# A change to a kernel

A Trainium2 kernel in raw Bass. Each change is traced through the code before it is run; then its result is given, and at the end why.

## The inputs

From the reference program:

~~~python
D_MODEL = 1024
BATCH = 1
SEQ = 512
DEPTH = 1
CHUNK = 64
POOL_WIDTH = 512
POOL_WINDOWS = (2, 4, 8, 16)
POOL_GROUPS = len(POOL_WINDOWS)
POOL_GROUP_DIM = POOL_WIDTH // POOL_GROUPS
MLSTM_WIDTH = 1024
MLSTM_HEADS = 4
MLSTM_HEAD_DIM = MLSTM_WIDTH // MLSTM_HEADS
CONV_WIDTH = 4
N_BRANCHES = 2
SPLITS = (POOL_WIDTH,
          POOL_WIDTH + MLSTM_WIDTH,
          POOL_WIDTH + 2 * MLSTM_WIDTH,
          POOL_WIDTH + 3 * MLSTM_WIDTH,
          POOL_WIDTH + 3 * MLSTM_WIDTH + 2 * MLSTM_HEADS)
IN_COLS = SPLITS[-1] + N_BRANCHES * D_MODEL
N_EXPERTS = 32
TOP_K = 4
D_FF = D_MODEL
SWIGLU_ALPHA = 1.702
SWIGLU_LIMIT = 7.0
EXPERT_BLOCK = 128
LN_EPS = 1e-5
DEEPNORM_ALPHA = (2.0 * DEPTH) ** 0.25
DEEPNORM_BETA = (8.0 * DEPTH) ** -0.25
kernel_name = 'hybrid_pool_mlstm_moe_encoder'
~~~

The reference program's inputs, by name, type and shape:

~~~text
x: float32 [1, 512, 1024]
ln0_g: float32 [1024]
ln0_b: float32 [1024]
w_in: float32 [1, 1024, 5640]
conv_w: float32 [1, 4, 1024]
conv_b: float32 [1, 1024]
w_q: float32 [1, 4, 256, 256]
w_k: float32 [1, 4, 256, 256]
b_if: float32 [1, 8]
mh_gain: float32 [1, 1024]
w_pool: float32 [1, 4, 128, 128]
b_pool: float32 [1, 512]
ls_pool: float32 [1, 512]
w_branch_pool: float32 [1, 512, 1024]
w_branch_mlstm: float32 [1, 1024, 1024]
w_out: float32 [1, 1024, 1024]
ln1_g: float32 [1, 1024]
ln1_b: float32 [1, 1024]
w_router: float32 [1, 1024, 32]
b_router: float32 [1, 32]
w_e1: float32 [1, 32, 1024, 2048]
b_e1: float32 [1, 32, 2048]
w_e2: float32 [1, 32, 1024, 1024]
b_e2: float32 [1, 32, 1024]
ln2_g: float32 [1, 1024]
ln2_b: float32 [1, 1024]
~~~

## The kernel

This version passes the check below. Parts that the changes do not touch are left out, as marked.

~~~python
from contextlib import ExitStack
import concourse.bass as bass
from concourse import mybir
F32 = mybir.dt.float32
U32 = mybir.dt.uint32
I32 = mybir.dt.int32
ALU = mybir.AluOpType
ACT = mybir.ActivationFunctionType
X_AXIS = mybir.AxisListType.X
P = 128
BANK = 512
def build_program(nc, A, out):
    _, S, D = A["x"].shape
    NT = S // P
    KD = D // P
    _, TAPS, MW = A["conv_w"].shape
    _, H, DH, _ = A["w_q"].shape
    _, PG, PGD, _ = A["w_pool"].shape
    PW = PG * PGD
    _, _, E = A["w_router"].shape
    FF = A["w_e2"].shape[2]
    KF = FF // P
    MC = MW // P
    CHANNEL_ROWS = (TAPS + 2) * MC + 2 * PG
    EC = DH // P
    TOPK = 4
    LN_EPS = 1e-5
    DEEP_ALPHA = 2.0 ** 0.25
    GLU_ALPHA = 1.702
    GLU_LIMIT = 7.0
    COL_P, COL_U, COL_V, COL_O = 0, PW, PW + MW, PW + 2 * MW
    COL_IF = PW + 3 * MW
    COL_G = COL_IF + 2 * H
    PANEL = 2 * P
    RING = 4
    WINDOWS = [2 ** (g + 1) for g in range(PG)]
    PAD = WINDOWS[-1]
    CPAD = TAPS - 1
    UST = S + CPAD + 1
    PST = S + PAD
    VW = DH + 1
    W_COLS = NT * S - P * NT * (NT - 1) // 2
    CAP = P
    ROUNDS = S // CAP
    N_ITER = ROUNDS * E
    NO_TOKEN = 1 << 20
    CG = 4
    TB = P // CG
    NB = CAP // TB
    HW_ = 2 * FF // CG
    YW = D // CG
    assert DH == PANEL and HW_ == BANK and NT == 4 and KD == 8
    w_in = A["w_in"][0]
    w_in_k = w_in.rearrange("(k p) n -> p k n", p=P)
    x_rows = A["x"][0]
    out_rows = out[0]
    x1_dram = nc.dram_tensor("x1_rows", (S, D), F32, kind="Internal").ap()
    y_dram = nc.dram_tensor("expert_rows", (S, TOPK, D), F32, kind="Internal").ap()
    y_quarters = y_dram.rearrange("t k (g n) -> (t k g) n", g=CG)
    with ExitStack() as ctx:
        def sb(name, cols, dt=F32, parts=P):
            return ctx.enter_context(nc.sbuf_tensor(name, [parts, cols], dt))
        def sem(name):
            return ctx.enter_context(nc.semaphore(name))
        X0 = sb("X0", NT * D)
        gain = sb("ln_gain", D)
        bias = sb("ln_bias", D)
        W1_COLS, W2_COLS = KD * 2 * FF, KF * D
        XT_AT = D
        B1_AT = XT_AT + KD * CAP
        B2_AT = B1_AT + 2 * FF
        HID_AT = B2_AT + D
        HID_COLS = NB * HW_ // 2
        Y_AT = HID_AT + 5 * HID_COLS
        REST_COLS = max(Y_AT + NB * YW, RING * KD * PANEL + MC * S)
        big = sb("big", W1_COLS + W2_COLS + P)
        rest = sb("rest", REST_COLS)
        gate_area = sb("gate_area", KD * S)
        P1 = sb("P1", NT * S)
        hn = sb("hn", NT * DH)
        ident = sb("ident", P)
        tri = sb("tri", P)
        tri_strict = sb("tri_strict", P)
        ones = sb("ones", BANK)
        head_sel = sb("head_sel", H * P)
        chan_rows = sb("chan_rows", P)
        chan = sb("chan", 64)
        gate_b = sb("gate_b", 2)
        m_line = sb("m_line", S)
        cols = sb("gate_cols", NT * 2 * H)
        wif = sb("w_if", KD * 2 * H)
        inv_cnt = sb("inv_cnt", PAD)
        stat = sb("stat", 96)
        wr = sb("w_router_sb", KD * E)
        br = sb("b_router_sb", E)
        top = sb("top", NT * 8)
        topi = sb("topi", NT * 8, U32)
        topf = sb("topf", NT * TOPK)
        gatew = sb("gatew", NT * TOPK)
        gsum = sb("gsum", 2 * NT)
# ... lines 101 to 110 left out
        blocks = m_line[:, 0:ROUNDS * E].bitcast(I32)
        def cut(t, at, *shape):
            n = 1
            for s in shape:
                n *= s
            v = t[:, at:at + n]
            if len(shape) == 2:
                return v.rearrange("p (a b) -> p a b", a=shape[0])
            if len(shape) == 3:
                return v.rearrange("p (a b c) -> p a b c", a=shape[0], b=shape[1])
            return v
        U_AT = KD * S
        V_AT = U_AT + MC * UST
        MIX_AT = V_AT + NT * H * VW
        P_AT = MIX_AT + PG * S
        Q_AT = P_AT + PG * PST
        K_AT = Q_AT + EC * S
        QK_AT = Q_AT + PG * S
        TMP_AT = QK_AT + 2 * H * EC * DH
        SIG_O_AT = TMP_AT + W_COLS
        assert SIG_O_AT + S <= W1_COLS + W2_COLS + P and P_AT + KD * D <= TMP_AT
        UC_AT = RING * KD * PANEL
        MERGE_ROWS = 2 * KD + PG + MC
        X0v = cut(X0, 0, NT, D)
        h0T = cut(big, 0, KD, S)
        uT = cut(big, U_AT, MC, UST)
        hnT = uT
        v_sb = cut(big, V_AT, NT, H, VW)
# ... lines 139 to 141 left out
        pool_w = cut(big, Q_AT, PG, S)
        qT = cut(big, Q_AT, EC, S)
        kT = cut(big, K_AT, EC, S)
        wqk = cut(big, QK_AT, 2 * H, EC, DH)
        wtmp = cut(big, TMP_AT, W_COLS)
        wout = cut(big, P_AT, KD, D)
        sig = cut(big, TMP_AT, 2, 2 * BANK)
        sig_o = [gate_area[:, MERGE_ROWS * P:MERGE_ROWS * P + S], big[:, SIG_O_AT:SIG_O_AT + S]]
        ring = cut(rest, 0, RING, KD, PANEL)
        ucT = cut(rest, UC_AT, MC, S)
        mergedT = ucT
        merge_w = [cut(gate_area, 0, MERGE_ROWS, P), cut(rest, 0, MERGE_ROWS, P)]
        x1T = [cut(rest, HID_AT + KD * P * b, KD, P) for b in range(2)]
        Pm = [P0, cut(P1, 0, NT, S)]
        hnv = cut(hn, 0, NT, DH)
        m_row = m_line[0:H, :]
        tile_stats = cut(stat, 0, NT, 16)
        var_all, rstd_all, newton_all = (tile_stats[:, :, c:c + 1] for c in (13, 14, 15))
        SLOTS_AT = N_ITER + 2
        FLOAT_AT = SLOTS_AT + NB * N_ITER
        SPREAD_AT = FLOAT_AT + N_ITER
        IOTA_AT = SPREAD_AT + NB * P
# ... lines 164 to 172 left out
        F_AT = 32
# ... lines 174 to 191 left out
        aT = cut(rest, HID_AT + 4 * HID_COLS, NB, 2, P)
        yS = cut(rest, Y_AT, NB, YW)
        gate_diag = place_oh
        yg = big[:, 0:NT * TOPK * D].rearrange("p (i k n) -> p i k n", i=NT, k=TOPK)
        ps = ctx.enter_context(nc.psum_tensor("ps", [P, 8, BANK], F32))
        x_landed = [sem(f"x_landed{i}") for i in range(NT)]
        ln_landed = sem("ln_landed")
        small_landed = sem("small_landed")
        wif_landed = sem("wif_landed")
        wpool_landed = sem("wpool_landed")
        wqk_landed = sem("wqk_landed")
        wout_landed = sem("wout_landed")
        router_landed = sem("router_landed")
        ring_landed = [sem(f"ring_landed{i}") for i in range(RING)]
        merge_landed = [sem(f"merge_landed{i}") for i in range(2)]
        pool_step = sem("pool_step")
        pool_mark = sem("pool_mark")
        consts_made = sem("consts_made")
        pads_made = sem("pads_made")
        dve_step = sem("dve_step")
        act_step = sem("act_step")
        h0_ready = sem("h0_ready")
        var_ready = sem("var_ready")
        rstd_ready = sem("rstd_ready")
        h0_tr = sem("h0_tr")
        h0T_ready = sem("h0T_ready")
        chan_tr = sem("chan_tr")
        chan_ready = sem("chan_ready")
        if_done = sem("if_done")
# ... lines 221 to 225 left out
        gemm_done = sem("gemm_done")
# ... lines 227 to 300 left out
        PANELS = ([("v", COL_V + PANEL * n, n) for n in range(H)]
# ... lines 302 to 304 left out
        V_ORDER = [NT * (h0 + h) + i for h0 in range(0, H, 2) for i in range(NT) for h in range(2)]
# ... lines 306 to 312 left out
        at = {what: n for n, what in enumerate(order)}
        PANEL_LAST = ([("v", NT * n + NT - 1) for n in range(H)] + [("p", 2 * n + 1) for n in range(PW // PANEL)]
                      + [("u", 2 * n + 1) for n in range(MW // PANEL)] + [("o", 2 * n + 1) for n in range(MW // PANEL)])
        S_AT = [(2, 0), (3, 0), (4, 0), (4, 256)]
        NORM0, NORM_H = 0, NT
        NORM1 = NORM_H + H
        NORM2 = NORM1 + NT
        W_AT = [S * j - P * j * (j - 1) // 2 for j in range(NT)]
        block = ctx.enter_context(nc.Block())
        @block.sync
        def _(sp):
            for i in range(NT):
                sp.dma_start(X0v[:, i, :], x_rows[P * i:P * (i + 1), :]).then_inc(x_landed[i], 16)
                if i == 0:
                    sp.dma_start(gain[:], A["ln0_g"].rearrange("(a d) -> a d", a=1).broadcast_to([P, D])).then_inc(ln_landed, 16)
                    sp.dma_start(bias[:], A["ln0_b"].rearrange("(a d) -> a d", a=1).broadcast_to([P, D])).then_inc(ln_landed, 16)
            for n, (_, c0, _) in enumerate(PANELS):
                if n >= RING:
                    sp.wait_ge(gemm_done, at[PANEL_LAST[n - RING]] + 1)
                sp.dma_start(ring[:, n % RING], w_in_k[:, :, c0:c0 + PANEL]).then_inc(ring_landed[n % RING], 16)
                if n == 1:
                    sp.dma_start(chan_rows[0:TAPS * MC, :], A["conv_w"][0].rearrange("t (c p) -> (t c) p", p=P)).then_inc(small_landed, 16)
                    r0 = TAPS * MC
                    for name, n in (("conv_b", MC), ("mh_gain", MC), ("b_pool", PG), ("ls_pool", PG)):
                        sp.dma_start(chan_rows[r0:r0 + n, :], A[name][0].rearrange("(c p) -> c p", p=P)).then_inc(small_landed, 16)
                        r0 += n
                    for j in range(2):
                        sp.dma_start(gate_b[F_AT * j:F_AT * j + H, j:j + 1], A["b_if"][0, H * j:H * (j + 1)].rearrange("(h a) -> h a", a=1)).then_inc(small_landed, 16)
                    sp.dma_start(wrv, A["w_router"][0].rearrange("(k p) e -> p k e", p=P)).then_inc(router_landed, 16)
                    sp.dma_start(br[:], A["b_router"][0:1, :].broadcast_to([P, E])).then_inc(router_landed, 16)
                    sp.dma_start(cut(wif, 0, KD, 2 * H), w_in_k[:, :, COL_IF:COL_IF + 2 * H]).then_inc(wif_landed, 16)
                if n == 3:
                    sp.wait_ge(h0_ready, NT)
                    sp.dma_start(gain[:], A["ln1_g"].broadcast_to([P, D])).then_inc(ln1_landed, 16)
                    sp.dma_start(bias[:], A["ln1_b"].broadcast_to([P, D])).then_inc(ln1_landed, 16)
                if n == 5:
                    sp.dma_start(cut(wpool, 0, PG, PGD), A["w_pool"][0].rearrange("g c d -> c g d")).then_inc(wpool_landed, 16)
                if n == 7:
                    for h in range(H):
                        for j, name in enumerate(("w_q", "w_k")):
                            sp.dma_start(wqk[:, 2 * h + j], A[name][0, h].rearrange("(c p) e -> p c e", p=P)).then_inc(wqk_landed, 16)
            w_bp = A["w_branch_pool"][0].rearrange("(k p) n -> p k n", p=P)
            w_bm = A["w_branch_mlstm"][0].rearrange("(k p) n -> p k n", p=P)
            for m in range(KD):
# ... lines 357 to 359 left out
                if m == 1:
                    sp.wait_ge(gemm_done, at[("o", MC - 1)] + 1)
                if m >= 2:
                    sp.wait_ge(y_done, m - 1)
# ... lines 364 to 370 left out
                if m == 1:
                    sp.wait_ge(gemm_done, len(order))
                    sp.dma_start(wout, A["w_out"][0].rearrange("(k p) n -> p k n", p=P)).then_inc(wout_landed, 16)
            sp.wait_ge(merged_ready, KD)
            def load_w1(it, e, first=False):
                for k in range(KD):
                    if not first:
                        sp.wait_ge(w1_used, KD * it - KD + k + 1)
                    elif k == KD - 1:
                        sp.wait_ge(wo_done, 2 * NT)
                    sp.dma_start(W1[:, k, :], A["w_e1"][0, e, P * k:P * (k + 1), :]).then_inc(w1_landed[k], 16)
            def load_w2(it, e, first=False):
                for k in range(KF // 2):
                    if not first:
                        sp.wait_ge(w2_used, (KF // 2) * it - KF // 2 + k + 1)
                    sp.dma_start(W2[:, k], A["w_e2"][0, e, 2 * P * k:2 * P * (k + 1), :].rearrange("(a p) n -> p a n", p=P)).then_inc(w2_landed[k], 16)
# ... lines 387 to 395 left out
            for i in range(NT):
                sp.wait_ge(out_ready, i + 1)
                sp.dma_start(out_rows[P * i:P * (i + 1), :], X0v[:, i, :]).then_inc(out_stored, 16)
            sp.wait_ge(out_stored, 16 * NT)
        @block.gpsimd
        def _(pool):
            n_step = [0]
            def step(ins):
                n_step[0] += 1
                ins.then_inc(pool_step, 1)
                pool.wait_ge(pool_step, n_step[0])
# ... lines 407 to 411 left out
            nc.gpsimd.memset(pT[:, :, 0:PAD], 0.0).then_inc(pads_made, 1)
            nc.gpsimd.memset(v_sb[:, :, :, DH:VW], 1.0).then_inc(pads_made, 1)
            step(nc.gpsimd.memset(tri[:], 1.0))
            step(nc.gpsimd.memset(tri_strict[:], 1.0))
# ... lines 416 to 430 left out
            for g in range(PG):
# ... lines 432 to 444 left out
                step(nc.gpsimd.tensor_scalar(pool_w[:, g, w:S], pool_w[:, g, w:S], 1.0 / w, None, ALU.mult))
                nc.gpsimd.tensor_tensor(pool_w[:, g, :], pool_w[:, g, :], pT[:, g, PAD:PST], ALU.subtract).then_inc(pooled_ready, 1)
            pool.wait_ge(pv_done, H * NT)
            step(nc.gpsimd.iota(iota_row, pattern=[[1, P]], base=0, channel_multiplier=0, allow_small_or_imprecise_dtypes=True))
# ... lines 449 to 453 left out
            pool.wait_ge(wo_done, 2 * NT)
            nc.gpsimd.memset(rest[:, B1_AT:HID_AT], 0.0).then_inc(bias_zeroed, 1)
            step(nc.gpsimd.memset(xg, 0.0))
            pool.wait_ge(x1_stored, 16 * NT)
            pool.wait_ge(tables_ready, 1)
            def own_wait():
                pool.sem_inc(pool_mark, 1)
            def gather(it, first=False):
                if not first:
                    pool.wait_ge(x_tr, it)
                    own_wait()
                nc.gpsimd.tensor_copy(idx[:], idx_table[:, bass.ds(it, 1)]).then_inc(idx_ready, 1)
                pool.wait_ge(idx_ready, it + 1)
                own_wait()
                pool.indirect_dma_start(out=xg, out_offset=None, in_=x1_dram,
                                        in_offset=bass.IndirectOffsetOnAxis(ap=idx[:, 0:1], axis=0),
                                        bounds_check=S - 1, oob_is_err=False).then_inc(xg_landed, 16)
            def scatter(it):
                pool.wait_ge(y_ready, it + 1)
                own_wait()
                nc.gpsimd.tensor_copy(slot[:], slot_table[:, bass.ds(it * NB - NB, NB)]).then_inc(slot_ready, 1)
                pool.wait_ge(slot_ready, it)
                own_wait()
                for b in range(NB):
                    pool.indirect_dma_start(out=y_quarters, out_offset=bass.IndirectOffsetOnAxis(ap=slot[:, b:b + 1], axis=0),
                                            in_=yS[:, b, :], in_offset=None,
                                            bounds_check=S * TOPK * CG - 1, oob_is_err=False).then_inc(y_stored, 16)
# ... lines 481 to 491 left out
            for i in range(NT):
                pool.wait_ge(yg_landed[i], 16)
                row = yg[:, i, TOPK - 1, :]
                step(nc.gpsimd.tensor_scalar(row, row, gatew[:, TOPK * i + TOPK - 1:TOPK * (i + 1)], None, ALU.mult))
                nc.gpsimd.tensor_tensor(X0v[:, i, :], X0v[:, i, :], row, ALU.add).then_inc(fourth_added, 1)
        @block.scalar
        def _(act):
            n_step = [0]
            def step(ins):
                n_step[0] += 1
                ins.then_inc(act_step, 1)
                act.wait_ge(act_step, n_step[0])
            def rstd(n):
                s0 = 16 * (n % 4)
                act.wait_ge(var_ready, n + 1)
                step(act.activation(stat[:, s0 + 14:s0 + 15], stat[:, s0 + 13:s0 + 14], ACT.Ln))
                act.activation(stat[:, s0 + 14:s0 + 15], stat[:, s0 + 14:s0 + 15], ACT.Exp, scale=-0.5).then_inc(rstd_ready, 1)
            def take(what, dst, func=ACT.Copy, scale=1.0):
                n = at[what]
                act.wait_ge(gemm_done, n + 1)
                act.activation(dst, ps[:, n % 2, 0:dst_cols(dst)], func, scale=scale).then_inc(gemm_out, 1)
            def dst_cols(dst):
                return dst.shape[-1]
            def take_h0T(i):
                act.wait_ge(h0_tr, i + 1)
                b = 4 + 2 * (i % 2)
                act.activation(h0T[:, :, P * i:P * (i + 1)], ps[:, b:b + 2, :].rearrange("p b (c t) -> p (b c) t", t=P), ACT.Copy).then_inc(h0T_ready, 1)
            def take_v(n):
                take(("v", V_ORDER[n]), v_sb[:, V_ORDER[n] % NT, V_ORDER[n] // NT, 0:DH])
            rstd(NORM0)
            take_h0T(0)
            rstd(NORM0 + 1)
            act.wait_ge(pads_made, 3)
            for i in range(NT):
                take_v(2 * i)
                if i + 1 < NT:
                    if i + 2 < NT:
                        rstd(NORM0 + i + 2)
                    take_h0T(i + 1)
                else:
                    act.wait_ge(chan_tr, 1)
                    act.activation(chan[:, 0:CHANNEL_ROWS], ps[:, 3, 0:CHANNEL_ROWS], ACT.Copy).then_inc(chan_ready, 1)
                take_v(2 * i + 1)
            for n in range(2 * NT, H * NT):
                take_v(n)
            act.wait_ge(if_done, 2)
            act.wait_ge(small_landed, 16 * 7)
            step(act.activation(t0_row, ps[F_AT:F_AT + H, 3, :], ACT.Abs, bias=gate_b[F_AT:F_AT + H, 1:2]))
            step(act.activation(t0_row, t0_row, ACT.Exp, scale=-1.0))
            act.activation(t0_row, t0_row, ACT.Ln, bias=1.0).then_inc(log_ready, 1)
            for g in range(PG):
                take(("p", g), pT[:, g, PAD:PST])
            act.wait_ge(tot_ready, 1)
            act.activation(em_row, em_row, ACT.Exp, scale=-1.0).then_inc(em_ready, 1)
            def silu(c):
                act.wait_ge(conv_ready, c + 1)
                act.activation(ucT[:, c, :], ucT[:, c, :], ACT.Silu).then_inc(silu_ready, 1)
# ... lines 549 to 553 left out
            def head_qk(h):
                for e in range(EC):
                    take(("qk", 2 * EC * h + e), qT[:, e, :], scale=float(DH) ** -0.5)
                for e in range(EC):
                    take(("qk", 2 * EC * h + EC + e), kT[:, e, :])
            def head_exp(h):
                for j in range(NT):
                    act.wait_ge(arg_ready, NT * h + j + 1)
                    w = wtmp[:, W_AT[j]:W_AT[j] + S - P * j]
                    act.activation(w, w, ACT.Exp, scale=-1.0).then_inc(w_ready, 1)
            def take_tr(h):
                for c in range(EC):
                    take(("tr", EC * h + c), hnT[:, EC * h + c, 0:S])
# ... lines 567 to 570 left out
            for h in range(H):
# ... lines 572 to 581 left out
                step(act.activation(rstd_all, var_all, ACT.Ln))
                act.activation(rstd_all, rstd_all, ACT.Exp, scale=-0.5).then_inc(rstd_ready, 1)
            take_tr(H - 1)
            for m in range(KD):
# ... lines 586 to 606 left out
            def take_xT(it1):
                act.wait_ge(x_tr, it1)
                act.activation(xT.rearrange("p c b t -> p c t b"), ps[:, 6:8, :].rearrange("p a (c t b) -> p (a c) t b", t=TB, b=NB), ACT.Copy).then_inc(xT_ready, 1)
            def take_actT(it):
                act.wait_ge(act_tr, it)
                act.activation(rest[:, HID_AT + 4 * HID_COLS:Y_AT], ps[:, 6:8, :].rearrange("p b t -> p (b t)"), ACT.Copy).then_inc(actT_ready, 1)
            def glu_sigmoid(it1):
                act.wait_ge(glu_ready, it1)
                act.activation(sS, gS, ACT.Sigmoid, scale=GLU_ALPHA).then_inc(sig_ready, 1)
            def load_b1(e):
                act.dma_start(b1_raw[0:P:TB, :],
                              A["b_e1"][0, bass.ds(e, 1), :].rearrange("a (g n) -> (a g) n", g=CG)).then_inc(b1_landed, 16)
            def load_b2(e):
                act.dma_start(b2_raw[0:P:TB, :],
                              A["b_e2"][0, bass.ds(e, 1), :].rearrange("a (g n) -> (a g) n", g=CG)).then_inc(b2_landed, 16)
# ... lines 622 to 629 left out
            act.wait_ge(x1_stored, 16 * NT)
            act.activation(X0[:], X0[:], ACT.Copy, scale=DEEP_ALPHA).then_inc(x1_scaled, 1)
            with act.Fori(1, n_it) as it:
                take_actT(it)
# ... lines 634 to 648 left out
        def _(dve):
            n_step = [0]
            def step(ins):
                n_step[0] += 1
                ins.then_inc(dve_step, 1)
                dve.wait_ge(dve_step, n_step[0])
            n_norm = [0]
            def piece_statistics(n, a, src):
                s0 = 16 * (n % 4)
                step(nc.vector.bn_stats(stat[:, s0 + 6 * a:s0 + 6 * a + 6], src))
            def close_statistics(n, pieces):
                s0 = 16 * (n % 4)
                step(nc.vector.bn_aggr(stat[:, s0 + 12:s0 + 14], stat[:, s0:s0 + 6 * pieces]))
                nc.vector.tensor_scalar(stat[:, s0 + 13:s0 + 14], stat[:, s0 + 13:s0 + 14], LN_EPS, None, ALU.add).then_inc(var_ready, 1)
            def statistics(n, src, width):
                pieces = max(1, width // BANK)
                w = width // pieces
                for a in range(pieces):
                    piece_statistics(n, a, src[:, w * a:w * (a + 1)])
                close_statistics(n, pieces)
            def newton(n):
                s0 = 16 * (n % 4)
                var, y, q = stat[:, s0 + 13:s0 + 14], stat[:, s0 + 14:s0 + 15], stat[:, s0 + 15:s0 + 16]
                dve.wait_ge(rstd_ready, n + 1)
                step(nc.vector.scalar_tensor_tensor(out=q, in0=y, scalar=var, in1=y, op0=ALU.mult, op1=ALU.mult))
                step(nc.vector.tensor_scalar(q, q, -0.5, 1.5, ALU.mult, ALU.add))
                step(nc.vector.tensor_tensor(y, y, q, ALU.mult))
                return y
            def layer_norm_center(n, t):
                s0 = 16 * (n % 4)
                step(nc.vector.scalar_tensor_tensor(out=t, in0=t, scalar=stat[:, s0 + 12:s0 + 13], in1=gain[:], op0=ALU.subtract, op1=ALU.mult))
            def layer_norm_scale(n, t, done):
                y = newton(n)
                nc.vector.scalar_tensor_tensor(out=t, in0=t, scalar=y, in1=bias[:], op0=ALU.mult, op1=ALU.add).then_inc(done, 1)
            for i in range(NT):
                dve.wait_ge(x_landed[i], 16)
                t = X0v[:, i, :]
                statistics(NORM0 + i, t, D)
                if i == 0:
                    dve.wait_ge(ln_landed, 32)
                layer_norm_center(NORM0 + i, t)
                layer_norm_scale(NORM0 + i, t, h0_ready)
            dve.wait_ge(if_done, 2)
            dve.wait_ge(small_landed, 16 * 7)
            dve.wait_ge(log_ready, 1)
            step(nc.vector.tensor_scalar(t1_row, ps[F_AT:F_AT + H, 3, :], gate_b[F_AT:F_AT + H, 1:2], 0.0, ALU.add, ALU.min))
            step(nc.vector.tensor_tensor(t1_row, t1_row, t0_row, ALU.subtract))
            dve.wait_ge(consts_made, 2)
            step(nc.vector.tensor_tensor_scan(f_row, ones[F_AT:F_AT + H, 0:S], t1_row, 0.0, ALU.mult, ALU.add))
            step(nc.vector.scalar_tensor_tensor(out=a_row, in0=ps[0:H, 2, :], scalar=gate_b[0:H, 0:1], in1=f_row, op0=ALU.add, op1=ALU.subtract))
            step(nc.vector.tensor_tensor_scan(m_row, ones[0:H, 0:S], a_row, 0.0, ALU.mult, ALU.max))
            nc.vector.tensor_tensor(em_row, f_row, m_row, ALU.add).then_inc(tot_ready, 1)
            dve.wait_ge(chan_ready, 1)
            r_b, r_g, r_bp, r_ls = TAPS * MC, (TAPS + 1) * MC, (TAPS + 2) * MC, (TAPS + 2) * MC + PG
            for c in range(MC):
                dve.wait_ge(gemm_out, at[("u", c)] + 1)
                for j in range(TAPS):
                    src = uT[:, c, j:j + S]
# ... lines 707 to 722 left out
            def head_args(h):
                dve.wait_ge(mb_done, h + 1)
                for j in range(NT):
                    if h >= 1:
                        dve.wait_ge(p_ready, NT * (h - 1) + j + 1)
                    nc.vector.tensor_scalar(wtmp[:, W_AT[j]:W_AT[j] + S - P * j], ps[:, 5, P * j:S], colv[:, j, h:h + 1], 0.0,
                                            ALU.subtract, ALU.max).then_inc(arg_ready, 1)
            def head_p(h):
                if h >= 2:
                    dve.wait_ge(pv_done, NT * (h - 1))
                dve.wait_ge(sc_done, h + 1)
                for j in range(NT):
                    dve.wait_ge(w_ready, NT * h + j + 1)
                    w = wtmp[:, W_AT[j]:W_AT[j] + S - P * j]
                    step(nc.vector.tensor_tensor(w[:, 0:P], w[:, 0:P], tri[:], ALU.mult))
                    b, c0 = S_AT[j]
                    nc.vector.tensor_tensor(Pm[h % 2][:, j, P * j:S], ps[:, b, c0:c0 + S - P * j], w, ALU.mult).then_inc(p_ready, 1)
            def head_norm(h):
                for i in range(NT):
# ... lines 742 to 747 left out
                    if h >= 1 and i == 0:
                        dve.wait_ge(gemm_done, at[("tr", EC * h - 1)] + 1)
                    nc.vector.tensor_scalar(hnv[:, i, :], acc_ps[:, 0:DH], stat[:, 65:66], None, ALU.mult).then_inc(num_read, 1)
                    dve.wait_ge(num_read, n + 1)
                    step(nc.vector.bn_stats(tile_stats[:, i, 0:6], hnv[:, i, :]))
# ... lines 753 to 762 left out
            def head_out(h):
                for c in range(EC):
                    m = EC * h + c
                    dve.wait_ge(gemm_out, at[("tr", m)] + 1)
                    dve.wait_ge(gemm_out, at[("o", m)] + 1)
                    nc.vector.scalar_tensor_tensor(out=hnT[:, m, 0:S], in0=hnT[:, m, 0:S], scalar=chan[:, r_g + m:r_g + m + 1],
                                                   in1=sig_o[c], op0=ALU.mult, op1=ALU.mult).then_inc(hout_ready, 1)
# ... lines 770 to 789 left out
            def top_experts(i):
                lg = logits[:, E * i:E * (i + 1)]
                dve.wait_ge(logits_done, i + 1)
                step(nc.vector.tensor_tensor(lg, ps[:, 6, E * i:E * (i + 1)], br[:], ALU.add))
                step(nc.vector.max(topv[:, i, :], lg))
                step(nc.vector.max_index(topiv[:, i, :], topv[:, i, :], lg))
                step(nc.vector.tensor_copy(tf[:, i, :], topiv[:, i, 0:TOPK]))
                step(nc.vector.tensor_tensor(oh[:, i], experts.broadcast_to([P, TOPK, E]),
                                             tf[:, i, :].rearrange("p (k a) -> p k a", a=1).broadcast_to([P, TOPK, E]), ALU.is_equal))
                nc.vector.tensor_reduce(mask[:, E * i:E * (i + 1)].rearrange("p (e a) -> p e a", a=1), oh[:, i].rearrange("p k e -> p e k"),
                                        X_AXIS, ALU.add).then_inc(mask_ready, 1)
# ... lines 801 to 869 left out
            def spread_b1(it1):
                dve.wait_ge(b1_landed, 16 * it1)
                nc.vector.memset(stat[:, 68:69], 0.0)
                nc.vector.stream_shuffle(b1_all, b1_raw, same_lane).then_inc(b1_spread, 1)
            def spread_b2(it):
                dve.wait_ge(y_ready, it)
                dve.wait_ge(b2_landed, 16 * it)
                nc.vector.memset(stat[:, 69:70], 0.0)
                nc.vector.stream_shuffle(b2_all, b2_raw, same_lane).then_inc(b2_spread, 1)
# ... lines 879 to 896 left out
            def take_y(it, first=False):
                dve.wait_ge(w2_used, it * (KF // 2))
                dve.wait_ge(b2_spread, it)
                if not first:
                    dve.wait_ge(y_stored, 16 * NB * it - 16 * NB)
                nc.vector.tensor_tensor(yS, ps[:, 4:6, :].rearrange("p a (b n) -> p (a b) n", n=YW),
                                        b2_all.rearrange("p (a n) -> p a n", a=1).broadcast_to([P, NB, YW]), ALU.add).then_inc(y_ready, 1)
            nc.vector.memset(stat[:, 66:67], 0.0).then_inc(y_ready, 1)
            for n in range(TOPK * NT):
                i, k = n // TOPK, n % TOPK
                nc.vector.tensor_scalar(gate_diag[:, n, :], ident[:], gw[:, i, k:k + 1], None, ALU.mult).then_inc(diags_ready, 1)
            spread_b1(1)
            swiglu(1, first=True)
# ... lines 910 to 935 left out
        @block.tensor
        def _(pe):
            mm = nc.tensor.matmul
            pe.wait_ge(consts_made, 2)
            def bank_for(n):
                if n >= 2:
                    pe.wait_ge(gemm_out, n - 1)
                return n % 2
            def h0_transposes(i):
                pe.wait_ge(h0_ready, i + 1)
                if i >= 2:
                    pe.wait_ge(h0T_ready, i - 1)
                b = 4 + 2 * (i % 2)
                for k in range(KD):
                    last = nc.tensor.transpose(ps[:, b + k // 4, P * (k % 4):P * (k % 4 + 1)], X0v[:, i, P * k:P * (k + 1)], ident[:])
                last.then_inc(h0_tr, 1)
            def v_product(n):
                i, h = V_ORDER[n] % NT, V_ORDER[n] // NT
                pe.wait_ge(ring_landed[h], 16)
                b = bank_for(n)
                for k in range(KD):
                    last = mm(ps[:, b, 0:DH], h0T[:, k, P * i:P * (i + 1)], ring[:, h, k, :], start=(k == 0), stop=(k == KD - 1))
                last.then_inc(gemm_done, 1)
            h0_transposes(0)
            for i in range(NT):
                pe.wait_ge(h0T_ready, i + 1)
                v_product(2 * i)
                if i + 1 < NT:
                    h0_transposes(i + 1)
                else:
                    pe.wait_ge(small_landed, 16 * 7)
                    nc.tensor.transpose(ps[:, 3, 0:CHANNEL_ROWS], chan_rows[0:CHANNEL_ROWS, :], ident[0:CHANNEL_ROWS, 0:CHANNEL_ROWS]).then_inc(chan_tr, 1)
                v_product(2 * i + 1)
            for n in range(2 * NT, H * NT):
                v_product(n)
            pe.wait_ge(wif_landed, 16)
            pe.wait_ge(chan_ready, 1)
            wifv = cut(wif, 0, KD, 2 * H)
            for k in range(KD):
                for j in range(2):
                    last = mm(ps[F_AT * j:F_AT * j + H, 2 + j, :], wifv[:, k, H * j:H * (j + 1)], h0T[:, k, :], start=(k == 0), stop=(k == KD - 1))
                    if k == KD - 1:
                        last.then_inc(if_done, 1)
            n_out = H * NT
            for n in range(H, H + PW // PANEL + MW // PANEL):
                pe.wait_ge(ring_landed[n % RING], 16 * (n // RING + 1))
                slot = ring[:, n % RING]
                for c in range(2):
                    b = bank_for(n_out)
                    for k in range(KD):
                        last = mm(ps[:, b, :], slot[:, k, P * c:P * (c + 1)], h0T[:, k, :], start=(k == 0), stop=(k == KD - 1))
                    last.then_inc(gemm_done, 1)
                    n_out += 1
                if n == H + PW // PANEL + MW // PANEL - 1:
                    pe.wait_ge(tot_ready, 1)
                    pe.wait_ge(em_ready, 1)
                    for i in range(NT):
                        for j, r in enumerate((a_row, em_row)):
                            last = nc.tensor.transpose(ps[:, 2, 2 * H * i + H * j:2 * H * i + H * (j + 1)], r[:, P * i:P * (i + 1)], ident[0:H, 0:H])
                    last.then_inc(rows_tr, 1)
                    pe.wait_ge(wpool_landed, 16)
                    wpv = cut(wpool, 0, PG, PGD)
                    for g in range(PG):
                        pe.wait_ge(pooled_ready, g + 1)
                        mm(ps[:, 4 + g, :], wpv[:, g, :], pool_w[:, g, :], start=True, stop=True).then_inc(mix_done, 1)
            def head_qk(h):
                if h == 0:
# ... lines 1003 to 1005 left out
                for j in range(2):
                    for e in range(EC):
                        b = bank_for(n)
                        for c in range(EC):
                            last = mm(ps[:, b, :], wqk[:, 2 * h + j, c, P * e:P * (e + 1)], ucT[:, EC * h + c, :], start=(c == 0), stop=(c == EC - 1))
                        last.then_inc(gemm_done, 1)
                        n += 1
                if h >= 1:
                    pe.wait_ge(arg_ready, NT * h)
                else:
                    pe.wait_ge(mixT_ready, PG)
                mm(ps[:, 5, :], cut(head_sel, 0, H, P)[0:H, h, :], m_row, start=True, stop=True).then_inc(mb_done, 1)
                pe.wait_ge(gemm_out, n)
                if h >= 1:
# ... lines 1020 to 1027 left out
            def head_pv(h):
                for i in range(NT):
                    n = NT * h + i
                    pe.wait_ge(p_ready, n + 1)
                    if n >= 2:
                        pe.wait_ge(num_read, n - 1)
                    for j in range(i + 1):
                        last = mm(ps[:, 6 + n % 2, 0:VW], Pm[h % 2][:, j, P * i:P * (i + 1)], v_sb[:, j, h, :], start=(j == 0), stop=(j == i))
                    last.then_inc(pv_done, 1)
            def head_tr(h):
                pe.wait_ge(hn_ready, NT * (h + 1))
                for c in range(EC):
                    b = bank_for(at[("tr", EC * h + c)])
                    for i in range(NT):
                        last = nc.tensor.transpose(ps[:, b, P * i:P * (i + 1)], hnv[:, i, P * c:P * (c + 1)], ident[:])
                    last.then_inc(gemm_done, 1)
            def branch_gates(m):
                gb = 2 if m % 2 == 0 else 6
# ... lines 1046 to 1056 left out
            def pool_product(m):
                if m == 0:
                    pe.wait_ge(mixT_ready, PG)
                    pe.wait_ge(p_ready, H * NT)
                for k in range(PG):
                    mm(ps[:, 4 if m % 2 == 0 else 0, :], merge_w[m % 2][:, 2 * KD + k, :], mixT[:, k, :], start=(k == 0), stop=(k == PG - 1))
            def mlstm_product(m):
                if m == 0:
                    pe.wait_ge(hout_ready, MC)
                for k in range(MC):
                    last = mm(ps[:, 5 if m % 2 == 0 else 1, :], merge_w[m % 2][:, 2 * KD + PG + k, :], hnT[:, k, 0:S], start=(k == 0), stop=(k == MC - 1))
                last.then_inc(y_done, 1)
# ... lines 1069 to 1096 left out
            def w_out_product(i, n, logits_of=None):
                if i >= 2:
                    pe.wait_ge(wo_read, 2 * (i - 2) + n + 1)
                for k in range(KD):
                    if k == KD // 2 and logits_of is not None:
                        router_logits(logits_of)
                    if i == 0 and n == 0:
                        pe.wait_ge(merged_ready, k + 1)
                    last = mm(ps[:, 2 + 2 * (i % 2) + n, :], mergedT[:, k, P * i:P * (i + 1)], wout[:, k, BANK * n:BANK * (n + 1)], start=(k == 0), stop=(k == KD - 1))
                last.then_inc(wo_done, 1)
            def x1_transposes(i):
                pe.wait_ge(x1_ready, i + 1)
                if i >= 1:
                    pe.wait_ge(x1T_ready, i)
                for k in range(KD):
                    last = nc.tensor.transpose(ps[:, k // 4, P * (k % 4):P * (k % 4 + 1)], X0v[:, i, P * k:P * (k + 1)], ident[:])
                last.then_inc(x1_tr, 1)
            def router_logits(i):
                pe.wait_ge(x1T_ready, i + 1)
                if i >= 1:
                    pe.wait_ge(mask_ready, i)
                for k in range(KD):
                    last = mm(ps[:, 6, E * i:E * (i + 1)], x1T[i % 2][:, k, :], wrv[:, k, :], start=(k == 0), stop=(k == KD - 1))
                last.then_inc(logits_done, 1)
            def ranks(i):
                pe.wait_ge(mask_ready, i + 1)
                if i >= 1:
                    pe.wait_ge(rank_read, i)
                for j in range(i + 1):
                    last = mm(ps[:, 7, E * i:E * (i + 1)], tri_strict[:] if j == i else ones[:, 0:P], mk[:, j, :], start=(j == 0), stop=(j == i))
                last.then_inc(rank_done, 1)
            def slots(i):
                for n in range(TOPK * i, TOPK * (i + 1)):
                    pe.wait_ge(pos_ready, 2 * n + 2)
                    last = mm(ps[:, 2, 0:N_ITER], place_oh[:, n, :], iter_oh[:, n, :], start=(n == 0), stop=(n == TOPK * NT - 1))
                return last
# ... lines 1133 to 1157 left out
            def x_transposes(it1):
                pe.wait_ge(xg_landed, 16 * it1)
                for k in range(KD):
                    last = nc.tensor.transpose(ps[:, 6 + k // 4, P * (k % 4):P * (k % 4 + 1)], xg[:, P * k:P * (k + 1)], ident[:])
                last.then_inc(x_tr, 1)
            def fc1_block(b, k0, used=False):
                for k in range(k0, k0 + 2):
                    for g in range(CG):
                        last = mm(ps[TB * g:TB * (g + 1), b, :], xT[:, k, b, :], W1[:, k, HW_ * g:HW_ * (g + 1)],
                                  start=(k == 0), stop=(k == KD - 1))
                    if used:
                        last.then_inc(w1_used, 1)
            def fc1_rows(it1, blocks, k0):
                for k in range(k0, k0 + 2):
                    pe.wait_ge(w1_landed[k], 16 * it1)
                with pe.If(blocks > 2):
                    with pe.If(blocks > 3):
                        fc1_block(3, k0)
                    fc1_block(2, k0)
                with pe.If(blocks > 1):
                    fc1_block(1, k0)
                fc1_block(0, k0, used=True)
            def act_transposes(it):
                pe.wait_ge(act_ready, it)
                for b in range(NB):
                    for a in range(2):
                        last = nc.tensor.transpose(ps[:, 6 + b // 2, P * (2 * (b % 2) + a):P * (2 * (b % 2) + a + 1)], aS[:, b, a, :], ident[:])
                last.then_inc(act_tr, 1)
            def fc2_block(b, k0, k1, used=False, first=False):
                for k in range(k0, k1):
                    for g in range(CG):
                        last = mm(ps[TB * g:TB * (g + 1), 4 + b // 2, YW * (b % 2):YW * (b % 2 + 1)],
                                  aT[:, b, k % 2, TB * (k // 2):TB * (k // 2 + 1)], W2[:, k // 2, k % 2, YW * g:YW * (g + 1)],
                                  start=(first and k == 0), stop=(k == KF - 1), skip_group_check=True)
                    if used and k % 2 == 1:
                        last.then_inc(w2_used, 1)
# ... lines 1194 to 1214 left out
            def blocks_of(n):
                return pe.value_load(blocks[0:1, bass.ds(n, 1)], min_val=1, max_val=NB)
# ... lines 1217 to 1254 left out
NAMES = ["x", "ln0_g", "ln0_b", "w_in", "conv_w", "conv_b", "w_q", "w_k", "b_if", "mh_gain", "w_pool", "b_pool", "ls_pool",
         "w_branch_pool", "w_branch_mlstm", "w_out", "ln1_g", "ln1_b", "w_router", "b_router", "w_e1", "b_e1", "w_e2", "b_e2",
         "ln2_g", "ln2_b"]
def kernel(**inputs):
# ... lines 1259 to 1263 left out
    for name in NAMES:
        a = np.ascontiguousarray(inputs[name])
        arrays[f"in_{name}"] = a
        aps[name] = nc.dram_tensor(f"in_{name}", a.shape, mybir.dt.from_np(a.dtype), kind="ExternalInput").ap()
    shape = inputs["x"].shape
    out = nc.dram_tensor("out_rows", shape, F32, kind="ExternalOutput").ap()
# ... lines 1270 to 1273 left out
~~~

## The check

Each version is built for the chip and then run in the instruction-level simulator with its race detector on. The run must end, and the outputs must be finite and agree with the reference within bounds. A version can fail by a data race, a semaphore race, a deadlock, NaN or inf, wrong values, a read of memory that it has not written, or a refusal by the build. The simulator fills memory that was never written with NaN and refuses most reads of bytes that still belong to an earlier tile.

## Change 1, to the kernel above

~~~diff
--- before.py
+++ after.py
@@ -84,11 +84,11 @@
         ones = sb("ones", BANK)
         head_sel = sb("head_sel", H * P)
         chan_rows = sb("chan_rows", P)
-        chan = sb("chan", 64)
+        chan = sb("chan", 64 + 2 * KD)
         gate_b = sb("gate_b", 2)
         m_line = sb("m_line", S)
         cols = sb("gate_cols", NT * 2 * H)
-        wif = sb("w_if", KD * 2 * H)
+        if_rows = sb("if_rows", NT * 2 * H)
         inv_cnt = sb("inv_cnt", PAD)
         stat = sb("stat", 96)
         wr = sb("w_router_sb", KD * E)
@@ -148,6 +148,10 @@
         sig = cut(big, TMP_AT, 2, 2 * BANK)
         sig_o = [gate_area[:, MERGE_ROWS * P:MERGE_ROWS * P + S], big[:, SIG_O_AT:SIG_O_AT + S]]
         ring = cut(rest, 0, RING, KD, PANEL)
+        last_v = cut(rest, (H - 1) * KD * PANEL, KD, PANEL + 2 * H)
+        GAIN_ROW = 64
+        gain_col, bias_col = (chan[:, GAIN_ROW + KD * n:GAIN_ROW + KD * (n + 1)] for n in range(2))
+        if_tok = cut(if_rows, 0, NT, 2 * H)
         ucT = cut(rest, UC_AT, MC, S)
         mergedT = ucT
         merge_w = [cut(gate_area, 0, MERGE_ROWS, P), cut(rest, 0, MERGE_ROWS, P)]
@@ -198,6 +202,11 @@
         ln_landed = sem("ln_landed")
         small_landed = sem("small_landed")
         wif_landed = sem("wif_landed")
+        ln0_rows_landed = sem("ln0_rows_landed")
+        ln0_tr = sem("ln0_tr")
+        ln0_cols_ready = sem("ln0_cols_ready")
+        xhat_ready = sem("xhat_ready")
+        if_out = sem("if_out")
         wpool_landed = sem("wpool_landed")
         wqk_landed = sem("wqk_landed")
         wout_landed = sem("wout_landed")
@@ -321,16 +330,25 @@
         block = ctx.enter_context(nc.Block())
         @block.sync
         def _(sp):
-            for i in range(NT):
+            def load_x(i):
                 sp.dma_start(X0v[:, i, :], x_rows[P * i:P * (i + 1), :]).then_inc(x_landed[i], 16)
-                if i == 0:
-                    sp.dma_start(gain[:], A["ln0_g"].rearrange("(a d) -> a d", a=1).broadcast_to([P, D])).then_inc(ln_landed, 16)
-                    sp.dma_start(bias[:], A["ln0_b"].rearrange("(a d) -> a d", a=1).broadcast_to([P, D])).then_inc(ln_landed, 16)
+            load_x(0)
+            for j, name in enumerate(("ln0_g", "ln0_b")):
+                sp.dma_start(chan_rows[GAIN_ROW + KD * j:GAIN_ROW + KD * (j + 1), :], A[name].rearrange("(c p) -> c p", p=P)).then_inc(ln0_rows_landed, 16)
             for n, (_, c0, _) in enumerate(PANELS):
                 if n >= RING:
                     sp.wait_ge(gemm_done, at[PANEL_LAST[n - RING]] + 1)
-                sp.dma_start(ring[:, n % RING], w_in_k[:, :, c0:c0 + PANEL]).then_inc(ring_landed[n % RING], 16)
-                if n == 1:
+                if n == H - 1:
+                    sp.dma_start(last_v[:, :, 0:PANEL], w_in_k[:, :, c0:c0 + PANEL]).then_inc(ring_landed[n], 16)
+                    sp.dma_start(last_v[:, :, PANEL:PANEL + 2 * H], w_in_k[:, :, COL_IF:COL_IF + 2 * H]).then_inc(wif_landed, 16)
+                else:
+                    sp.dma_start(ring[:, n % RING], w_in_k[:, :, c0:c0 + PANEL]).then_inc(ring_landed[n % RING], 16)
+                if n < NT - 1:
+                    load_x(n + 1)
+                if n == H - 1:
+                    sp.dma_start(gain[:], A["ln0_g"].rearrange("(a d) -> a d", a=1).broadcast_to([P, D])).then_inc(ln_landed, 16)
+                    sp.dma_start(bias[:], A["ln0_b"].rearrange("(a d) -> a d", a=1).broadcast_to([P, D])).then_inc(ln_landed, 16)
+                if n == H - 1:
                     sp.dma_start(chan_rows[0:TAPS * MC, :], A["conv_w"][0].rearrange("t (c p) -> (t c) p", p=P)).then_inc(small_landed, 16)
                     r0 = TAPS * MC
                     for name, n in (("conv_b", MC), ("mh_gain", MC), ("b_pool", PG), ("ls_pool", PG)):
@@ -340,8 +358,7 @@
                         sp.dma_start(gate_b[F_AT * j:F_AT * j + H, j:j + 1], A["b_if"][0, H * j:H * (j + 1)].rearrange("(h a) -> h a", a=1)).then_inc(small_landed, 16)
                     sp.dma_start(wrv, A["w_router"][0].rearrange("(k p) e -> p k e", p=P)).then_inc(router_landed, 16)
                     sp.dma_start(br[:], A["b_router"][0:1, :].broadcast_to([P, E])).then_inc(router_landed, 16)
-                    sp.dma_start(cut(wif, 0, KD, 2 * H), w_in_k[:, :, COL_IF:COL_IF + 2 * H]).then_inc(wif_landed, 16)
-                if n == 3:
+                if n == 5:
                     sp.wait_ge(h0_ready, NT)
                     sp.dma_start(gain[:], A["ln1_g"].broadcast_to([P, D])).then_inc(ln1_landed, 16)
                     sp.dma_start(bias[:], A["ln1_b"].broadcast_to([P, D])).then_inc(ln1_landed, 16)
@@ -513,11 +530,22 @@
             def dst_cols(dst):
                 return dst.shape[-1]
             def take_h0T(i):
-                act.wait_ge(h0_tr, i + 1)
-                b = 4 + 2 * (i % 2)
-                act.activation(h0T[:, :, P * i:P * (i + 1)], ps[:, b:b + 2, :].rearrange("p b (c t) -> p (b c) t", t=P), ACT.Copy).then_inc(h0T_ready, 1)
+                if i == 0:
+                    act.wait_ge(ln0_cols_ready, 1)
+                for k in range(KD):
+                    act.wait_ge(h0_tr, KD * i + k + 1)
+                    b = 4 + 2 * (i % 2) + k // 4
+                    act.activation(h0T[:, k, P * i:P * (i + 1)], ps[:, b, P * (k % 4):P * (k % 4 + 1)], ACT.Identity,
+                                   scale=gain_col[:, k:k + 1], bias=bias_col[:, k:k + 1]).then_inc(h0T_ready, 1)
             def take_v(n):
-                take(("v", V_ORDER[n]), v_sb[:, V_ORDER[n] % NT, V_ORDER[n] // NT, 0:DH])
+                i, h = V_ORDER[n] % NT, V_ORDER[n] // NT
+                if h == H - 1:
+                    act.wait_ge(gemm_done, at[("v", V_ORDER[n])] + 1)
+                    act.activation(if_tok[:, i, :], ps[:, n % 2, DH:DH + 2 * H], ACT.Copy).then_inc(if_out, 1)
+                take(("v", V_ORDER[n]), v_sb[:, i, h, 0:DH])
+            act.preload_act_table_set("natural_log_exp_and_others")
+            act.wait_ge(ln0_tr, 1)
+            act.activation(chan[:, GAIN_ROW:GAIN_ROW + 2 * KD], ps[:, 3, 0:2 * KD], ACT.Copy).then_inc(ln0_cols_ready, 1)
             rstd(NORM0)
             take_h0T(0)
             rstd(NORM0 + 1)
@@ -684,10 +712,15 @@
                 dve.wait_ge(x_landed[i], 16)
                 t = X0v[:, i, :]
                 statistics(NORM0 + i, t, D)
-                if i == 0:
-                    dve.wait_ge(ln_landed, 32)
-                layer_norm_center(NORM0 + i, t)
-                layer_norm_scale(NORM0 + i, t, h0_ready)
+                y = newton(NORM0 + i)
+                nc.vector.tensor_scalar(t, t, stat[:, 16 * i + 12:16 * i + 13], y, ALU.subtract, ALU.mult).then_inc(xhat_ready, 1)
+            dve.wait_ge(ln_landed, 32)
+            for i in range(NT):
+                t = X0v[:, i, :]
+                dve.wait_ge(xhat_ready, i + 1)
+                dve.wait_ge(h0_tr, KD * (i + 1))
+                step(nc.vector.tensor_tensor(t, t, gain[:], ALU.mult))
+                nc.vector.tensor_tensor(t, t, bias[:], ALU.add).then_inc(h0_ready, 1)
             dve.wait_ge(if_done, 2)
             dve.wait_ge(small_landed, 16 * 7)
             dve.wait_ge(log_ready, 1)
@@ -942,40 +975,50 @@
                     pe.wait_ge(gemm_out, n - 1)
                 return n % 2
             def h0_transposes(i):
-                pe.wait_ge(h0_ready, i + 1)
-                if i >= 2:
-                    pe.wait_ge(h0T_ready, i - 1)
+                pe.wait_ge(xhat_ready, i + 1)
                 b = 4 + 2 * (i % 2)
                 for k in range(KD):
-                    last = nc.tensor.transpose(ps[:, b + k // 4, P * (k % 4):P * (k % 4 + 1)], X0v[:, i, P * k:P * (k + 1)], ident[:])
-                last.then_inc(h0_tr, 1)
+                    if i >= 2:
+                        pe.wait_ge(h0T_ready, KD * (i - 2) + k + 1)
+                    nc.tensor.transpose(ps[:, b + k // 4, P * (k % 4):P * (k % 4 + 1)], X0v[:, i, P * k:P * (k + 1)], ident[:]).then_inc(h0_tr, 1)
             def v_product(n):
                 i, h = V_ORDER[n] % NT, V_ORDER[n] // NT
                 pe.wait_ge(ring_landed[h], 16)
                 b = bank_for(n)
+                w = DH
+                if h == H - 1:
+                    pe.wait_ge(wif_landed, 16)
+                    w = DH + 2 * H
                 for k in range(KD):
-                    last = mm(ps[:, b, 0:DH], h0T[:, k, P * i:P * (i + 1)], ring[:, h, k, :], start=(k == 0), stop=(k == KD - 1))
+                    if n == 0:
+                        pe.wait_ge(h0T_ready, k + 1)
+                    rhs = last_v[:, k, :] if h == H - 1 else ring[:, h, k, :]
+                    last = mm(ps[:, b, 0:w], h0T[:, k, P * i:P * (i + 1)], rhs, start=(k == 0), stop=(k == KD - 1))
                 last.then_inc(gemm_done, 1)
+            def gate_rows():
+                pe.wait_ge(chan_ready, 1)
+                for j in range(2):
+                    for i in range(NT):
+                        pe.wait_ge(if_out, i + 1)
+                        last = mm(ps[F_AT * j:F_AT * j + H, 2 + j, P * i:P * (i + 1)], if_tok[:, i, H * j:H * (j + 1)], ident[:], start=True, stop=True)
+                    last.then_inc(if_done, 1)
+            pe.wait_ge(ln0_rows_landed, 32)
+            nc.tensor.transpose(ps[:, 3, 0:2 * KD], chan_rows[GAIN_ROW:GAIN_ROW + 2 * KD, :],
+                                ident[GAIN_ROW:GAIN_ROW + 2 * KD, GAIN_ROW:GAIN_ROW + 2 * KD]).then_inc(ln0_tr, 1)
             h0_transposes(0)
             for i in range(NT):
-                pe.wait_ge(h0T_ready, i + 1)
+                if i >= 1:
+                    pe.wait_ge(h0T_ready, KD * (i + 1))
                 v_product(2 * i)
                 if i + 1 < NT:
                     h0_transposes(i + 1)
                 else:
                     pe.wait_ge(small_landed, 16 * 7)
+                    pe.wait_ge(ln0_cols_ready, 1)
                     nc.tensor.transpose(ps[:, 3, 0:CHANNEL_ROWS], chan_rows[0:CHANNEL_ROWS, :], ident[0:CHANNEL_ROWS, 0:CHANNEL_ROWS]).then_inc(chan_tr, 1)
                 v_product(2 * i + 1)
             for n in range(2 * NT, H * NT):
                 v_product(n)
-            pe.wait_ge(wif_landed, 16)
-            pe.wait_ge(chan_ready, 1)
-            wifv = cut(wif, 0, KD, 2 * H)
-            for k in range(KD):
-                for j in range(2):
-                    last = mm(ps[F_AT * j:F_AT * j + H, 2 + j, :], wifv[:, k, H * j:H * (j + 1)], h0T[:, k, :], start=(k == 0), stop=(k == KD - 1))
-                    if k == KD - 1:
-                        last.then_inc(if_done, 1)
             n_out = H * NT
             for n in range(H, H + PW // PANEL + MW // PANEL):
                 pe.wait_ge(ring_landed[n % RING], 16 * (n // RING + 1))
@@ -986,6 +1029,8 @@
                         last = mm(ps[:, b, :], slot[:, k, P * c:P * (c + 1)], h0T[:, k, :], start=(k == 0), stop=(k == KD - 1))
                     last.then_inc(gemm_done, 1)
                     n_out += 1
+                if n == H:
+                    gate_rows()
                 if n == H + PW // PANEL + MW // PANEL - 1:
                     pe.wait_ge(tot_ready, 1)
                     pe.wait_ge(em_ready, 1)
~~~

### Trace

1. Hunks in order.
- `chan` grows to 80 columns; `w_if` is replaced by `if_rows` (32 columns).
- Views: `last_v` over `rest`, `gain_col`/`bias_col` over `chan[:, 64:80]`, `if_tok`.
- Five semaphores: `ln0_rows_landed`, `ln0_tr`, `ln0_cols_ready`, `xhat_ready`, `if_out`.
- SP: x tiles interleave with panels; LN0 rows go to `chan_rows[64:80]`; panel 3 goes to `last_v` beside the gate weights; gain, bias and small loads move to n == 3, LN1 rows to n == 5.
- ACT: `take_h0T` becomes eight per-chunk Identity ops with scale and bias; `take_v` also copies the gate columns; a table preload and a copy out of bank 3 are added.
- DVE: normalises to xhat, then applies gain and bias in a second loop.
- PE: per-chunk `h0_tr`, per-chunk `h0T_ready` waits, 264-wide products for head 3, a `chan_rows[64:80]` transpose into bank 3, and `gate_rows` into banks 2 and 3 after panel 4.

2. Space and overlap. `last_v` starts at 3*8*256 = 6144 and holds 8*264 = 2112 columns, so it ends at 8256. `UC_AT` is 8192, so 64 columns lie in `ucT[:, 0, 0:64]`. Could conv output destroy gate weights? DVE's conv first passes `dve.wait_ge(gemm_out, at[("u", c)] + 1)`. ACT's take follows `gemm_done` of a u product, and PE issues u products after all v products, with MATMULs completing in program order. The weights have been consumed by then. Panel 7 reuses slot 3 after `gemm_done` of `("v", 15)`, the last of `V_ORDER`. Closed.

3. The SP loop rebinds `n`. Inside the n == 3 block, `for name, n in (...)` leaves n = PG = 4. The following tests are `n == 5` and `n == 7`, so neither fires wrongly. `load_x(n + 1)` runs before the rebinding at n = 0, 1, 2, giving tiles 1 to 3. `small_landed` collects 1 + 4 + 2 = 7 DMAs, which matches 16*7.

4. LN0 columns. `chan_rows` has 128 partitions; CHANNEL_ROWS = 6*8 + 8 = 56, so rows 64 to 79 are free. PE waits `ln0_rows_landed` 32 and `consts_made` 2, then transposes 16 rows starting at partition 64, against an identity block at the same partitions; 64 is a legal row-tile start. The result `ps[:, 3, 0:16]` is copied to `chan[:, 64:80]`, and `take_h0T(0)` waits `ln0_cols_ready` 1. Column k holds gain[128k + p] on partition p, which suits h0T chunk k. The later channel transpose waits `ln0_cols_ready`, so the write-after-read in bank 3 is ordered. The preload call names the set that has Ln and Exp; its builder behaviour is not printed.

5. DVE. For each tile, `newton` waits `rstd_ready` n+1 and steps y; the two pointer scalars are both F32. The second loop waits `xhat_ready` i+1 for its own write and `h0_tr` 8(i+1) for PE's reads before overwriting X0. LN0 gain is loaded at n == 3 and waited with `ln_landed` 32; LN1 rows overwrite it after `h0_ready` 4. Does a later reader of X0 lose the ordering that PE's former `h0_ready` wait gave? SP waits `h0_ready` before issuing panels 6 onward and `wout`, on which the output products depend. The order survives.

6. Gate rows. For head 3, positions 9, 11, 13 and 15 give i = 0 to 3, so `if_out` counts 1 to 4 in the order that `gate_rows` waits. The product width 264 fits a 512-column bank. ACT reads columns 256:264 before its take raises `gemm_out`, so PE's reuse of the bank is held. `if_tok` slice [128, 4] against `ident` yields [4, 128] at columns 128*i; start=True clears bits without erasing the other columns, and nothing accumulates. `if_done` reaches 2. ACT waits for that before taking p products; PE reaches `gate_rows` after products 16 and 17, which need `gemm_out` 15 and 16, all from v takes. No cycle.

7. Chunked transposes, first trip i = 0. PE runs, with no wait between chunks for i < 2, `nc.tensor.transpose(ps[:, b + k // 4, P * (k % 4):P * (k % 4 + 1)], ...).then_inc(h0_tr, 1)`. Chunks 0 to 3 go to bank 4, chunks 4 to 7 to bank 5. ACT's side is `act.wait_ge(h0_tr, KD * i + k + 1)` and then a read of `ps[:, b, ...]` for chunk k alone. With `h0_tr` = 1, ACT may read bank 4 columns 0:128 over all 128 partitions. Is PE finished with bank 4 then? It still has to write columns 128:256, 256:384 and 384:512 there. Nothing makes PE hold for `h0T_ready`, since that wait is under `if i >= 2`. Nothing makes ACT hold for `h0_tr` 4.

8. Does disjoint bytes close it? The Trainium skill's PSUM page says a TensorE write and a ScalarE read in one bank and quadrant at once raise PSUM_COLLISION, disjoint columns included; the hardware does not arbitrate. The removed form waited for one `h0_tr` increment per whole tile and read both banks only afterwards. So chunk 1's write and chunk 0's read are unordered accesses to bank 4, and ACT has just been freed by `rstd(NORM0)`, on which this tile depends anyway.

9. Other trips. i = 1 has the same pattern in banks 6 and 7. For i = 2, `h0T_ready` 8*0 + k + 1 is already met, because PE waited 16 at i = 1; so the reuse wait is harmless, but within the tile chunks k+1 and k again share a bank. The last trip i = 3 repeats it. The printed router code, by contrast, waits `mask_ready` between disjoint columns of bank 6.

10. `v_product(0)` waits `h0T_ready` k+1 per chunk; it uses bank 0 and reads SBUF data already landed. Sound.

11. Weighing: values, counts, overlaps and waits trace through. The one fault is the PE-write against ACT-read within one bank in all four tiles, met at the first transposed tile and open on every schedule that lets PE stream the chunks. The forecast is a data race of the PSUM bank kind; the doubt left is whether the detector judges by bank or by bytes.

Verdict before the run: it fails with a data race (chance of passing: 35 in 100).

### Result

The version failed with a data race.

~~~text
PsumBankConflict: PSUM bank conflict (core 0): Activation READ(ps) and the earlier PE WRITE(ps) both use PSUM bank 4, partitions 0-31, and nothing orders them: the earlier instruction is PE instruction #5 and engine Activation is only synchronized with PE instructions through #2.
Prior Instruction I-2171 :  PE Matmult out=[dt.float32@ps_set+2432:[[4096, 128], [1, 128]]] in=[dt.float32@ident_set:[[128, 128], [1, 128]], dt.float32@X0_set+384:[[4096, 128], [1, 128]]] start_tensor_calc=True stop_tensor_calc=True is_transpose=True tile_size=(128, 128) tile_position=(0, 0)  update:S[h0_tr]++1
Current Instruction I-570 : ACT Activation wait:S[h0_tr]>=1 out=[dt.float32@big_set:[[24704, 128], [1, 128]]] in=[dt.float32@ps_set+2048:[[4096, 128], [1, 128]], dt.float32@chan_set+72:[[80, 128], [1, 1]], dt.float32@chan_set+64:[[80, 128], [1, 1]], 0] func=ActivationFunctionType.Identity  update:S[h0T_ready]++1
~~~

## Trying a fix

Steps 7 and 8 found it. Activation #I-570 waits `h0_tr` 1, PE #2, and reads chunk 0 at 2048; PE #5 writes chunk 3 at 2432 in the same bank 4. ACT must wait for the bank's fourth transpose; steps 7 and 9 place the same slip in banks 5 to 7.

~~~diff
--- before.py
+++ after.py
@@ -534,5 +534,5 @@
                     act.wait_ge(ln0_cols_ready, 1)
                 for k in range(KD):
-                    act.wait_ge(h0_tr, KD * i + k + 1)
+                    act.wait_ge(h0_tr, KD * i + 4 * (k // 4) + 4)
                     b = 4 + 2 * (i % 2) + k // 4
                     act.activation(h0T[:, k, P * i:P * (i + 1)], ps[:, b, P * (k % 4):P * (k % 4 + 1)], ACT.Identity,
~~~

Thresholds become 4 and 8 in each tile, so no PE write to a bank is open when ACT reads it. PE issues the four transposes of a bank without needing that tile's `h0T_ready`, and tiles 2 and 3 ask only for counts already reached, so no cycle appears. Chunked copies and products stay. The doubt is a second fault behind the first, in `gate_rows`, the columns shared by `last_v` and `ucT`, or unprinted lines. Chance of passing: 82 in 100.

The patched version passed the check.

The run confirms that waiting for counts 4 and 8 of each tile closes the reported conflict, and no second fault showed; the patched version was not run on a chip. The patch cures the fault: it gives up only the reading of a bank's early chunks while its later ones are written. PE's reuse wait, `KD * (i - 2) + k + 1`, still counts chunks and is safe by the earlier wait for 16 or 24. Counting it by bank would be sturdier.

## Why change 1 failed

The deciding rule is on the Trainium skill's PSUM page and in the message: two engines must not be unordered on one bank and quadrant, whatever the columns. Before the change, one increment after a tile's last transpose protected every read.

A chip could be harmed: that page says such a pair, when the two accesses coincide, raises PSUM_COLLISION and the reader mostly gets wrong data (this kernel: not run on a chip).

The trace in hindsight. The forecast was right. Step 7 decided it, by asking whether PE was finished with bank 4 when `h0_tr` is 1; step 8 refused disjoint columns as an excuse, and both hold. The result settles step 11's doubt: the detector judges by bank and partitions. Step 4 left the table preload open; the patched version, which leaves that call alone, passed, so the build takes it. Step 9's claim that the later tiles have the same fault was not tested separately, since the message stops at the first tile and the patch mends all four at once.

To carry over. When a change splits one completion signal into per-chunk signals so that another engine can start early, check whether the chunks share a PSUM bank and quadrant. If they do, a wait for the reader's own columns is not enough: either the reader waits for the last write to that bank and quadrant, or the writer waits for each read before it writes there again.
